# A change to a kernel

A Trainium2 kernel in Tile. Each change is traced through the code before it is run; then its result is given, and at the end why.

## The inputs

From the reference program:

~~~python
D_MODEL = 1024
BATCH = 1
SEQ = 1024
DEPTH = 2
GRID_W = 64
CTX_LEN = 256
HEAD_DIM = 64
RWKV_HEADS = 6
GQA_Q_HEADS = 6
GQA_KV_HEADS = 2
GQA_REP = GQA_Q_HEADS // GQA_KV_HEADS
NA_HEADS = 4
RWKV_W = RWKV_HEADS * HEAD_DIM
GQA_W = GQA_Q_HEADS * HEAD_DIM
GQA_KV_W = GQA_KV_HEADS * HEAD_DIM
NA_W = NA_HEADS * HEAD_DIM
D_MIX = RWKV_W + GQA_W + NA_W
DECAY_RANK = 32
ICLR_RANK = 32
RWKV_CONV_W = 3 * RWKV_W + 2 * DECAY_RANK + 2 * ICLR_RANK
RWKV_SPLIT = (RWKV_W, 2 * RWKV_W, 3 * RWKV_W, 3 * RWKV_W + 2 * DECAY_RANK)
_SPLIT_SIZES = (RWKV_CONV_W, RWKV_W, GQA_W, GQA_KV_W, GQA_KV_W, GQA_W, NA_W, NA_W, NA_W, NA_W)
D_IN = sum(_SPLIT_SIZES)
SPLIT_POINTS = tuple(int(s) for s in np.cumsum(_SPLIT_SIZES)[:-1])
Q_BLOCK = 128
NA_WIN_ROWS = 8
NA_WIN_COLS = 16
ROPE_THETA = 10000.0
DEEPNORM_ALPHA = (2 * DEPTH) ** 0.25
DEEPNORM_BETA = (8 * DEPTH) ** -0.25
LN_EPS = 1e-5
RMS_EPS = 1e-6
GN_EPS = 64e-5
kernel_name = 'hymba_style_rwkv7_gqa_natten_dit'
def setup_inputs(seed: int = 0) -> dict:
    key = jax.random.key(seed)
    ks = jax.random.split(key, 24)
    def n(k, shape):
        return jax.random.normal(k, shape, jnp.float32)
    inv_d = D_MODEL ** -0.5
    return {
        'x': n(ks[0], (BATCH, SEQ, D_MODEL)),
        'c': n(ks[1], (BATCH, D_MODEL)),
        'ctx': n(ks[2], (BATCH, CTX_LEN, D_MODEL)),
        'c_ctx': n(ks[3], (D_MODEL,)),
        'w_mod': n(ks[4], (DEPTH, D_MODEL, 3 * D_MODEL)) * (0.5 * inv_d),
        'b_mod': 0.01 * n(ks[5], (DEPTH, 3 * D_MODEL)),
        'w_in': n(ks[6], (DEPTH, D_MODEL, D_IN)) * inv_d,
        'w_out': n(ks[7], (DEPTH, D_MIX, D_MODEL)) * (DEEPNORM_BETA * D_MIX ** -0.5),
        'rwkv_conv': jnp.array([0.25, 0.5, 0.25], jnp.float32)[None, :, None]
                     + 0.05 * n(ks[8], (DEPTH, 3, RWKV_CONV_W)),
        'decay_w0': n(ks[9], (DEPTH, 2, RWKV_W)),
        'decay_w2': 0.1 * n(ks[10], (DEPTH, 2, DECAY_RANK, RWKV_W)),
        'iclr_a0': 0.5 * n(ks[11], (DEPTH, 2, RWKV_W)),
        'iclr_a2': 0.1 * n(ks[12], (DEPTH, 2, ICLR_RANK, RWKV_W)),
        'rwkv_k_k': 0.85 + 0.05 * n(ks[13], (DEPTH, RWKV_W)),
        'rwkv_k_a': 1.0 + 0.05 * n(ks[14], (DEPTH, RWKV_W)),
        'rwkv_r_k': 0.1 * n(ks[15], (DEPTH, RWKV_HEADS, HEAD_DIM)),
        'rwkv_gn_g': 1.0 + 0.05 * n(ks[16], (DEPTH, RWKV_W)),
        'rwkv_gn_b': 0.01 * n(ks[17], (DEPTH, RWKV_W)),
        'gqa_q_norm': 1.0 + 0.05 * n(ks[18], (DEPTH, HEAD_DIM)),
        'gqa_k_norm': 1.0 + 0.05 * n(ks[19], (DEPTH, HEAD_DIM)),
        'na_rpb': 0.1 * n(ks[20], (DEPTH, NA_HEADS, 2 * NA_WIN_ROWS - 1, 2 * NA_WIN_COLS - 1)),
        'ln_g': 1.0 + 0.05 * n(ks[21], (DEPTH, D_MODEL)),
        'ln_b': 0.01 * n(ks[22], (DEPTH, D_MODEL)),
    }
def setup_inputs(seed=0):
    import zlib
    import numpy as np
    out = dict(_drawn_inputs(seed))
    spreads = {}
    factors = {'ctx': 8.0,
     'c_ctx': 5.728,
     'b_mod': 8.0,
     'decay_w2': 8.0,
     'iclr_a0': 3.971,
     'iclr_a2': 4.967,
     'rwkv_k_k': 29.394,
     'rwkv_k_a': 8.0,
     'rwkv_r_k': 2.894,
     'rwkv_gn_g': 8.0,
     'rwkv_gn_b': 64.0,
     'gqa_q_norm': 8.0,
     'gqa_k_norm': 8.0,
     'na_rpb': 64.0,
     'ln_b': 3.888}
    for name, (base, spread) in spreads.items():
        noise = np.random.default_rng([zlib.crc32(name.encode()), seed]).standard_normal(out[name].shape)
        drawn = base * np.exp(spread * noise) if base else spread * noise
        out[name] = __import__('jax').numpy.asarray(drawn.astype(out[name].dtype))
    for name, factor in factors.items():
        out[name] = (out[name] * factor).astype(out[name].dtype)
    return out
~~~

## The kernel

This version passes the check below. Parts that the changes do not touch are left out, as marked.

~~~python
from contextlib import ExitStack
import numpy as np
import concourse.bass as bass
import concourse.tile as tile
from concourse import mybir
F32 = mybir.dt.float32
F32R = mybir.dt.float32r
AF = mybir.ActivationFunctionType
ALU = mybir.AluOpType
AX = mybir.AxisListType
PSUM = bass.MemoryType.PSUM
DRAM = bass.MemoryType.DRAM
D = 1024
T = 1280
# ... lines 15 to 34 left out
def body(tc, a):
    nc = tc.nc
    st = ExitStack()
    const = st.enter_context(tc.tile_pool(name="const", bufs=1))
# ... lines 39 to 152 left out
        with tc.high_priority(offset=200):
            return sw, wp, load()
    def layer_proj(l, hd, fw, lay, mid):
# ... lines 156 to 161 left out
        lay.update(lowrank(l, const, s2.enter_context(tc.tile_pool(name=f"aw{l}", bufs=1, reuse_waits="tile"))))
# ... lines 163 to 390 left out
    def h_first(hd):
        sw, wp, load = first_weights(0, later=True)
        with ExitStack() as es:
            wq = es.enter_context(tc.tile_pool(name="wm", bufs=3, reuse_waits="tile"))
            xp = es.enter_context(tc.tile_pool(name="xs", bufs=3, reuse_waits="tile"))
            es.enter_context(tc.tile_pool(name="pn", bufs=4, space=PSUM))
# ... lines 397 to 430 left out
    def lowrank(l, pool, apool):
        zw = [pool.tile([98, 384], F32R, tag=f"zw{d}", name=f"zw{d}") for d in range(2)]
        aw = [apool.tile([96, 384], F32R, tag=f"aw{d}", name=f"aw{d}") for d in range(2)]
        with tc.tile_pool(name=f"lr{l}", bufs=2) as lp:
# ... lines 435 to 447 left out
        return dict(zw=zw, aw=aw)
# ... lines 449 to 452 left out
    NW = T // 128
# ... lines 454 to 457 left out
    def rwkv(l, lay):
# ... lines 459 to 488 left out
        mark = {}
        def behind(ins, eng):
            if eng in mark:
                follow(ins, mark[eng])
        def wave_pre(w):
            dc = r2.tile([128, 2, 4, 3], F32, tag="dc", name="dc", bufs=4)
            prep[w] = dict(dc=dc, d=[], g=[])
            for d in range(2):
                t0 = 128 * wave_block(w, d)
                need_r = not (last and t0 < TC)
                ld = {}
                for nm, ix in (("r", 0), ("kk", 1), ("kd", 2 + d), ("bd", 4 + d)):
                    if nm == "r" and not need_r:
                        continue
                    t = r3.tile([128, 3, 128], F32, tag="ld" + nm, name="ld" + nm, bufs=2 if nm == "r" else 1)
                    nc.sync.dma_start(out=t, in_=rw_d[ix, :, :, t0:t0 + 128].rearrange("c p t -> p c t"))
                    ld[nm] = t
                ps = pa.tile([128, 384], F32, tag="pp", name="psz")
                zs = r2.tile([98, 128], F32R, tag="zs", name="zs")
                nc.gpsimd.dma_start(out=zs, in_=zs_d[d, :, t0:t0 + 128])
                nc.tensor.matmul(out=ps, lhsT=zs, rhs=zw[d], start=True, stop=True)
                th = r3.tile([128, 384], F32, tag="th", name="th")
                nc.scalar.activation(out=th, in_=ps, func=AF.Tanh, scale=0.5)
                nc.vector.tensor_scalar(out=th, in0=th, scalar1=1.0, scalar2=None, op0=ALU.add)
                cu = pa.tile([128, 3, 4, 32], F32, tag="pp", name="pcu")
                for c in range(3):
                    nc.tensor.matmul(out=cu[:, c], lhsT=th[:, 128 * c:128 * c + 128], rhs=tri[:, d], start=True, stop=True)
                lp = r2.tile([128, 3, 4, 33], F32, tag="lp", name="lp")
                iv = r3.tile([128, 3, 4, 32], F32, tag="iv", name="iv")
                o = 1 - d
                nc.gpsimd.memset(lp[:, :, :, 32 * d:32 * d + 1], 1.0)
                nc.scalar.activation(out=lp[:, :, :, o:o + 32], in_=cu, func=AF.Exp, scale=-0.5 * EM05)
                nc.scalar.activation(out=iv, in_=cu, func=AF.Exp, scale=0.5 * EM05)
                nc.scalar.copy(dc[:, d], lp[:, :, :, 32 * o:32 * o + 1].rearrange("p c j o -> p (j o) c"))
                kb = r2.tile([128, 3, 4, 64], F32, tag="kb", name="kb", bufs=2)
                v4 = lambda t: t.rearrange("p c (j t) -> p c j t", t=32)
                nc.vector.tensor_tensor(out=kb[:, :, :, 32 * d:32 * d + 32], in0=v4(ld["kd"]), in1=iv, op=ALU.mult)
                nc.gpsimd.tensor_tensor(out=kb[:, :, :, 32 - 32 * d:64 - 32 * d], in0=v4(ld["bd"]), in1=iv, op=ALU.mult)
                g = G[(2 * w + d) % 6]
                for p in range(2):
                    rs_ = slice(64 * p, 64 * p + 64)
                    gv = g[rs_, :, :, p, :].rearrange("q j c f -> q c j f")
                    nc.gpsimd.memset(g[64 - 64 * p:128 - 64 * p, :, :, p, 0:64 if need_r else 32], 0.0)
                    nc.gpsimd.tensor_tensor(out=gv[:, :, :, 0:32], in0=v4(ld["kk"])[rs_], in1=lp[rs_, :, :, d:d + 32], op=ALU.mult)
                    if need_r:
                        nc.gpsimd.tensor_tensor(out=gv[:, :, :, 32:64], in0=v4(ld["r"])[rs_], in1=lp[rs_, :, :, o:o + 32], op=ALU.mult)
                prep[w]["g"].append(g)
                prep[w]["d"].append((kb, 64 if need_r else 32))
        def wave_low(w):
            for d in range(2):
                for p in range(2):
                    q = QSA[d][p]
                    nc.sync.dma_start(out=ls_d[w % 2, q:q + 32], in_=prep[w]["g"][d][q:q + 32, :, :, p, 0:32])
            for d in range(2):
                for p in range(2):
                    q = QSA[d][p]
                    for b in range(2):
                        ln = 64 * d + 24 * (1 - p) + 12 * b
                        nc.sync.dma_start(out=lin[ln:ln + 12], in_=ls_d[w % 2, q + 16 * b:q + 16 * b + 16, :, :, 16 * b:16 * b + 16].rearrange("i j c t -> (j c) i t"))
        def wave_gram(w):
            for d in range(2):
                g, kb = prep[w]["g"][d], prep[w]["d"][d][0]
                nr = prep[w]["d"][d][1]
                for h in range(2):
                    gt = pa.tile([128, 3, 2, 64], F32, tag="pp", name="gt")
                    for c in range(3):
                        for i in range(2):
                            nc.tensor.matmul(out=gt[64 * i:64 * i + 64, c, :, :nr], lhsT=kb[:, c, 2 * h + i, :], rhs=g[:, 2 * h + i, c, :, :nr],
                                             start=True, stop=True, tile_position=(0, 64 * i))
                    for i in range(2):
                        rs_ = slice(64 * i, 64 * i + 64)
                        for p in range(2):
                            nc.vector.tensor_tensor(out=g[64 - 64 * p:128 - 64 * p, 2 * h + i, :, p, :nr], in0=gt[rs_, :, p, :nr],
                                                    in1=msk[rs_, d, :nr].unsqueeze(1).to_broadcast([64, 3, nr]), op=ALU.mult)
        def wave_kt(w):
            prep[w]["s"] = S[2 * w % 4:2 * w % 4 + 2]
            for d in range(2):
                g, kb = prep[w]["s"][d], prep[w]["d"][d][0]
                for h in range(2):
                    kt = pa.tile([128, 3, 128], F32, tag="pp", name="kt")
                    for c in range(3):
                        nc.tensor.transpose(kt[:, c, :], kb[:, c, 2 * h:2 * h + 2, :].rearrange("q j f -> q (j f)"), ident)
                    for p in range(2):
                        os_ = slice(64 - 64 * p, 128 - 64 * p)
                        for j in range(2):
                            nc.scalar.copy(g[os_, 2 * h + j, :, p, :], kt[64 * j:64 * j + 64, :, 64 * p:64 * p + 64])
        def wave_inv(w):
            nn = r2.tile([128, 16, 16], F32, tag="nn", name="nn")
            behind(nc.vector.tensor_copy(nn[0:64], lin[0:64].rearrange("p i t -> p t i")), "v")
            behind(nc.vector.tensor_copy(nn[64:128], lin[64:128]), "v")
            e = r2.tile([128, 16, 16], F32, tag="e", name="e")
            nc.gpsimd.memset(e, 0.0)
            nc.gpsimd.memset(e.rearrange("p i t -> p (i t)")[:, 0:256:17], 1.0)
            tmp_ = r2.tile([128, 64], F32, tag="tmp", name="tmp")
            for j in range(15):
                n = 15 - j
                tmp = tmp_[:, 0:n * (j + 1)].rearrange("p (n k) -> p n k", k=j + 1)
                nc.vector.tensor_tensor(out=tmp, in0=nn[:, j + 1:, j:j + 1].to_broadcast([128, n, j + 1]),
                                        in1=e[:, j:j + 1, :j + 1].to_broadcast([128, n, j + 1]), op=ALU.mult)
                nc.vector.tensor_tensor(out=e[:, j + 1:, :j + 1], in0=e[:, j + 1:, :j + 1], in1=tmp, op=ALU.subtract)
            ee = r2.tile([128, 16, 2, 16], F32, tag="nn", name="ee")
            for d in range(2):
                ls_ = slice(64 * d, 64 * d + 64)
                nc.vector.tensor_copy(ee[ls_, :, 1 - d, :], e[ls_].rearrange("p i t -> p t i"))
                nc.scalar.copy(ee[ls_, :, d, :], e[ls_])
            for d in range(2):
                for p in range(2):
                    q = QSA[d][p]
                    for b in range(2):
                        ln = 64 * d + 24 * (1 - p) + 12 * b
                        nc.sync.dma_start(
                            out=inv_d[w % 2, q + 16 * b:q + 16 * b + 16, :, :, 16 * b:16 * b + 16].rearrange("i x c t -> c (i x) t"),
                            in_=ee[ln:ln + 12].rearrange("p i x t -> p (i x) t"))
            di = r2.tile([128, 2, 4, 3, 32], F32, tag="di", name="di")
            nc.sync.dma_start(out=di.rearrange("p x j c t -> p x (j c) t"), in_=inv_d[w % 2])
            prep[w]["di"] = di
        def wave_merge(w):
            gs, di = prep[w]["g"], prep[w]["di"]
            po = di[:, 0]
            tt = r2.tile([128, 4, 3, 32], F32, tag="tt", name="tt", bufs=2)
            for x_, lhs in enumerate((None, po)):
                mg = pa.tile([128, 4, 3, 32], F32, tag="pp", name="mg")
                for j in range(4):
                    for c in range(3):
                        for d in range(2):
                            for p in range(2):
                                q = QSA[d][p]
                                nc.tensor.matmul(out=mg[q:q + 32, j, c, :], lhsT=(gs[d][q:q + 32, j, c, p, 0:32] if lhs is None else lhs[q:q + 32, j, c, :]),
                                                 rhs=di[q:q + 32, x_, j, c, :], start=True, stop=True, tile_position=(q, q))
                if lhs is None:
                    nc.vector.tensor_tensor(out=po, in0=mg, in1=omk.unsqueeze(1).unsqueeze(1).to_broadcast([128, 4, 3, 32]), op=ALU.mult)
# ... lines 620 to 626 stand in the diff
            if not (last and w < 2):
                yst = r2.tile([128, 4, 3, 64], F32, tag="yst", name="yst")
            for j in range(4):
                s = 4 * w + j
                x, xn = X[s % NX], X[(s + 1) % NX]
                jc = (j, 3 - j)
                for d in range(2):
                    t0 = 128 * wave_block(w, d) + 32 * jc[d]
                    for p in range(2):
                        q, qs = QV[d][p], QSA[d][p]
                        nc.sync.dma_start(out=x[q:q + 32, d, :, p, :],
                                          in_=vt_d[t0:t0 + 32, :].rearrange("t (c e v) -> t c e v", c=3, e=2)[:, :, p, :])
                        ms = nc.gpsimd.memset(x[qs:qs + 32, d, :, p, :], 0.0)
                for c in range(3):
                    for d in range(2):
                        for p in range(2):
                            q = QSA[d][p]
                            nc.tensor.matmul(out=rs[q:q + 32, c, :], lhsT=gs[d][:, jc[d], c, p, 0:32], rhs=x[:, d, c, p, :],
                                             start=True, stop=True, tile_position=(0, q))
                rsb = r2.tile([128, 3, 64], F32, tag="rsb", name="rsb")
                nc.scalar.copy(rsb, rs)
                for f in pend:
                    f()
                pend.clear()
                for c in range(3):
                    for d in range(2):
                        for p in range(2):
                            q = QSA[d][p]
                            nc.tensor.matmul(out=sa[q:q + 32, c, :], lhsT=tt[q:q + 32, jc[d], c, :], rhs=rsb[q:q + 32, c, :],
                                             start=True, stop=True, tile_position=(q, q))
                for d in range(2):
                    for p in range(2):
                        q = QSA[d][p]
                        eng = nc.scalar.copy if (d, p) != (1, 1) else nc.vector.tensor_copy
                        eng(x[q:q + 32, d, :, p, :], sa[q:q + 32])
                for d in range(2):
                    for c in range(3):
                        for p in range(2):
                            nc.tensor.matmul(out=z[64 * p:64 * p + 64, d, c, :], lhsT=ss[d][:, jc[d], c, p, :], rhs=x[:, d, c, p, :],
                                             start=True, stop=True, tile_position=(0, 64 * p))
                if s < 4 * NW - 1:
# ... lines 668 to 677 stand in the diff
        def out_step(w, j, x, jc, gs, yst):
            y = pa.tile([128, 3, 64], F32, tag="pp", name="py")
            for c in range(3):
                for d in range(2):
                    for p in range(2):
                        q = QSA[d][p]
                        nc.tensor.matmul(out=y[q:q + 32, c, :], lhsT=gs[d][:, jc[d], c, p, 32:64], rhs=x[:, d, c, p, :],
                                         start=True, stop=True, tile_position=(0, q))
            nc.scalar.copy(yst[:, j], y)
            if j == 3:
                for d in range(2):
                    for p in range(2):
                        q = QSA[d][p]
                        nc.sync.dma_start(out=y_d[d, 128 * w:128 * w + 128, :][:, 192 * p:192 * p + 192].rearrange("(j t) f -> t j f", t=32),
                                          in_=yst[q:q + 32].rearrange("t j c v -> t j (c v)"))
        def dcj(v, j):
            return bass.AP(tensor=v.tensor, offset=v.offset, ap=[v.ap[0], [21 - 6 * j, 2], [1, 3], [0, 64]])
        hv = lambda t: t.rearrange("p h v -> p (h v)")
        def out_load(b, odd):
            t4 = ("th", "iv") if odd else ("ldkd", "ldbd")
            if odd:
                y, yb = r3.tile([128, 6, 64], F32, tag="ldkk", name="yo", bufs=1), r2.tile([128, 6, 64], F32, tag="lp", name="yo")
            else:
                y, yb = (r3.tile([128, 6, 64], F32, tag="ldr", name="yo", bufs=2) for _ in range(2))
            bv, gt = (r3.tile([128, 3, 128], F32, tag=t, name="go", bufs=1) for t in t4)
            ts_ = slice(128 * b, 128 * b + 128)
            nc.sync.dma_start(out=hv(y), in_=y_d[0, ts_, :])
            for j in range(4):
                st_ = (7 if b < 2 else 47) - 4 * b - j
                nc.sync.dma_start(out=hv(yb)[32 * j:32 * j + 32], in_=y_d[1, 32 * st_:32 * st_ + 32, :])
            nc.sync.dma_start(out=bv, in_=rw_d[6, :, :, ts_].rearrange("c p t -> p c t"))
            nc.sync.dma_start(out=gt, in_=gate_d[0:3, :, ts_].rearrange("c p t -> p c t"))
            return ts_, y, yb, bv, gt
        def out_block(ts_, y, yb, bv, gt):
            behind(nc.gpsimd.tensor_tensor(out=y, in0=y, in1=yb, op=ALU.add), "g")
            sm = r3.tile([128, 2, 6], F32, tag="sm", name="sm")
            behind(nc.vector.tensor_reduce(out=sm[:, 0], in_=y, op=ALU.add, axis=AX.X), "v")
            nc.vector.tensor_scalar(out=sm[:, 0], in0=sm[:, 0], scalar1=-1.0 / 64, scalar2=None, op0=ALU.mult)
            nc.vector.tensor_tensor(out=y, in0=y, in1=sm[:, 0].unsqueeze(2).to_broadcast([128, 6, 64]), op=ALU.add)
            nc.scalar.activation(out=yb, in_=y, func=AF.Square)
            nc.vector.tensor_reduce(out=sm[:, 1], in_=yb, op=ALU.add, axis=AX.X)
            nc.vector.tensor_scalar(out=sm[:, 1], in0=sm[:, 1], scalar1=1.0 / 64, scalar2=GN_EPS, op0=ALU.mult, op1=ALU.add)
            nc.gpsimd.tensor_tensor(out=sm[:, 1], in0=sm[:, 1], in1=nhalf[:, 0:1].to_broadcast([128, 6]), op=ALU.pow)
            nc.vector.tensor_tensor(out=yb.rearrange("p (c e) v -> p e c v", e=2), in0=y.rearrange("p (e c) v -> p e c v", e=2),
                                    in1=sm[:, 1].rearrange("p (e c) -> p e c", e=2).unsqueeze(3).to_broadcast([128, 2, 3, 64]), op=ALU.mult)
            ps = pa.tile([128, 3, 128], F32, tag="pp", name="pso")
            for c in range(3):
                nc.tensor.transpose(ps[:, c], hv(yb)[:, 128 * c:128 * c + 128], ident)
            for c in range(3):
                nc.scalar.activation(out=y.rearrange("p (c e) v -> p c (e v)", e=2)[:, c], in_=ps[:, c], func=AF.Identity,
                                     scale=pp[:, l, PC_GG + c:PC_GG + c + 1], bias=pp[:, l, PC_GB + c:PC_GB + c + 1])
            ybc = y.rearrange("p (c e) v -> p c (e v)", e=2)
# ... lines 730 to 747 stand in the diff
                    loaded.append(out_load(waiting.pop(0), i))
        for f in pend:
            f()
        for f in loaded:
            out_block(*f)
        es.close()
    def attention(l):
        last = l == DEPTH - 1
        lo = TC if last else 0
        es = ExitStack()
        kw = dict(side="right", reuse_waits="tile")
        ap1 = es.enter_context(tc.tile_pool(name=f"at{l}", bufs=1, **kw))
        ap2 = es.enter_context(tc.tile_pool(name=f"au{l}", bufs=2, **kw))
        pst = es.enter_context(tc.tile_pool(name=f"pst{l}", bufs=2, space=PSUM, side="right"))
        py = es.enter_context(tc.tile_pool(name=f"py{l}", bufs=1, space=PSUM, side="right"))
        wn = es.enter_context(tc.tile_pool(name=f"wn{l}", bufs=1, **kw))
        ms = mod_spread(((1, 2),) if last else ((0, 2), (1, 1), (1, 0)), wn, pst)
        onec = ap1.tile([128, 32], F32, tag="onec", name="onec")
        nc.vector.memset(onec, 1.0)
        nl = [0]
        k2s = [ap1.tile([65, T], F32R, tag=f"k2{i}", name=f"k2{i}") for i in range(2)]
        for z in k2s:
            nc.vector.tensor_scalar(out=z[64:65, :], in0=ident[64:65, 0:64].unsqueeze(2).to_broadcast([1, 64, 20]), scalar1=0.0, scalar2=1.0, op0=ALU.mult, op1=ALU.add)
        nk = [0]
        def dup(src, c0=0):
            nl[0] += 1
            sg_ = ap2.tile([128, T], F32, tag="k1", name="stg") if nl[0] == 2 else ap2.tile([128, T], F32, tag="stg", name="stg", bufs=1)
            eng = nc.scalar if nl[0] <= 2 else nc.sync
            for i in range(2):
                eng.dma_start(out=sg_[64 * i:64 * i + 64, c0:], in_=src[:, c0:])
            return sg_
        def load_k(h):
            sg_ = dup(k_d[h])
            k1 = ap2.tile([128, T], F32R, tag="k1", name="k1")
            k2 = k2s[nk[0] % 2]
            nk[0] += 1
            nc.scalar.copy(k1, sg_)
            nc.gpsimd.tensor_tensor(out=k2[0:64, :], in0=sg_[0:64, :], in1=k1[0:64, :], op=ALU.subtract)
            return k1, k2
        def load_q(h):
            sg_ = dup(q_d[h], lo)
            q1 = ap2.tile([128, T], F32R, tag="q1", name="q1")
            q2 = ap2.tile([65, T], F32R, tag="q2", name="q2")
            nc.scalar.copy(q1[:, lo:], sg_[:, lo:])
            nc.scalar.copy(q2[0:64, lo:], q1[0:64, lo:])
            nc.gpsimd.tensor_tensor(out=q1[64:128, lo:], in0=sg_[64:128, lo:], in1=q1[64:128, lo:], op=ALU.subtract)
            return q1, q2
        def load_v(src, col):
            v = ap2.tile([128, 10, 64], F32, tag="v", name="v")
            nc.sync.dma_start(out=v, in_=src[:, :, col:col + 64].rearrange("j p c -> p j c"))
            return v
        def pair_max(q, k, jobs, nq, bias):
            nm = ap2.tile([128, 8], F32, tag="nm", name="nm")
            for i, job in enumerate(jobs):
                q0 = job["q0"]
                for qt in range(nq // 128):
                    qc = q0 + 128 * qt
                    pcs = job["parts"](qt)
                    mx = ap2.tile([128, 4], F32, tag="mx", name="mx", bufs=4)
                    for n_, (c0, o, bcol) in enumerate(pcs):
                        sp_ = pst.tile([128, 512], F32, tag="sm", name="sm", bufs=2)
                        nc.tensor.matmul(out=sp_[:, :o], lhsT=q[0][:, qc:qc + 128], rhs=k[0][:, c0:c0 + o], start=True, stop=True)
                        if bcol is None:
                            nc.vector.tensor_reduce(out=mx[:, n_:n_ + 1], in_=sp_[:, :o], op=ALU.max, axis=AX.X)
                        else:
                            nc.vector.tensor_tensor_reduce(out=sp_[:, :o], in0=sp_[:, :o], in1=bias[0][:, bcol:bcol + o], scale=1.0, scalar=-3.0e38,
                                                           op0=ALU.add, op1=ALU.max, accum_out=mx[:, n_:n_ + 1])
                        if n_ == len(pcs) - 1:
                            nc.vector.tensor_reduce(out=nm[:, 4 * i + qt:4 * i + qt + 1], in_=mx[:, :len(pcs)], op=ALU.max, axis=AX.X, negate=True)
                        yield
            for i, job in enumerate(jobs):
                q0 = job["q0"]
                mt = pst.tile([128, 512], F32, tag="sm", name="mt", bufs=2)
                for qt in range(nq // 128):
                    nc.tensor.matmul(out=mt[64:65, 128 * qt:128 * qt + 128], lhsT=nm[:, 4 * i + qt:4 * i + qt + 1], rhs=ident, start=True, stop=True, tile_position=(0, 64))
                nc.scalar.copy(q[1][64:65, q0:q0 + nq], mt[64:65, :nq])
                yield
        def pair_main(q, k, v, jobs, nq, och, bias, end):
            gt = ap2.tile([128, 512], F32, tag="gt", name="gtl")
            ct, cr = divmod(och, 128)
# ... lines 828 to 839 left out
            def weigh(stop=False):
                lanes = [[], []]
                for x_ in range(max(len(u[3]) for u in todo)):
                    for i, first, pt, tiles in todo:
                        t, cc, _ = tiles[x_]
# ... lines 845 to 860 left out
                todo.clear()
                after.clear()
# ... lines 863 to 949 left out
        def job(q0, steps, parts):
            return dict(q0=q0, steps=steps, parts=parts)
# ... lines 952 to 991 left out
        while True:
# ... lines 993 to 999 left out
            if cur is not None:
# ... lines 1001 to 1004 left out
                for i, _ in enumerate(pair_main(*cur, nxt is None)):
# ... lines 1006 to 1009 left out
                    if n_it >= 20 and n_it % 3 == 0:
                        next(ms, None)
# ... lines 1012 to 1014 left out
            if mg is not None:
                for _ in mg:
# ... lines 1017 to 1022 left out
        for _ in ms:
# ... lines 1024 to 1037 left out
    def out_proj(l, so, ow, x_src, x_dst, hd):
# ... lines 1039 to 1191 left out
        for _ in nm:
# ... lines 1193 to 1197 left out
    with tc.tile_pool(name="zt", bufs=1) as ztp:
# ... lines 1199 to 1250 left out
    same = (i // 32) == (j // 32)
# ... lines 1252 to 1256 left out
    of, ob = (ii >= 16) & (t < 16), (ii < 16) & (t >= 16)
# ... lines 1258 to 1288 left out
~~~

## The check

Each version is built for the chip and then run in the instruction-level simulator with its race detector on. The run must end, and the outputs must be finite and agree with the reference within bounds. A version can fail by a data race, a semaphore race, a deadlock, NaN or inf, wrong values, a read of memory that it has not written, or a refusal by the build. The simulator fills memory that was never written with NaN and refuses most reads of bytes that still belong to an earlier tile. Tile gives a tile its slot at its first write; tiles of one tag take their slots in the order in which the code first writes them, while other ready work may be reordered; a deadlock over slots is found when the kernel is built. The race detector takes semaphore waits and drains, with what follows from them, as order. Queue order serves between TensorE's matmuls and transposes, except in the row-tile case below; on another engine it does not order a compute instruction's write after an earlier compute instruction's read, whatever the distance. It also counts as data races, when nothing orders them, two engines on one PSUM bank and 32-partition quadrant, reads included; two matmuls from different row tiles of one tiling mode into one bank and quadrant; and two Pool instructions in which different Q7 cores both read or both write the same 16 partitions, the cores being counted from each operand's start partition. A wait on an engine's compute instruction covers its earlier compute instructions. Most reads of SBUF or PSUM bytes last written under another tensor's name are refused, padding included.

## Change 1, to the kernel above

~~~diff
--- before.py
+++ after.py
@@ -620,7 +620,7 @@
                 else:
                     nc.vector.tensor_tensor(out=tt, in0=mg, in1=di[:, 1], op=ALU.subtract)
             prep[w]["tt"] = tt
-        def wave_chain(w):
+        def wave_chain(w, between):
             pr = prep.pop(w)
             gs, ss, dc, tt = pr["g"], pr["s"], pr["dc"], pr["tt"]
             yst = None
@@ -668,10 +668,12 @@
                     for p in range(2):
                         o = slice(64 * p, 64 * p + 64)
                         up = nc.vector.tensor_tensor(out=xn[o, :, :, p, :], in0=z[o], in1=dcj(dc[o, 0, j], j), op=ALU.mult)
-                    if j == 1:
-                        mark.update(v=up, g=ms)
+                    mark.update(v=up, g=ms)
                 if yst is not None:
                     pend.append(lambda j=j, x=x, jc=jc: out_step(w, j, x, jc, gs, yst))
+                for f, v in between[j]:
+                    if v < NW:
+                        f(v)
             for f in pend:
                 f()
             pend.clear()
@@ -730,18 +732,21 @@
             nc.gpsimd.tensor_tensor(out=ybc, in0=ybc, in1=bv, op=ALU.add)
             nc.vector.tensor_tensor(out=ybc, in0=ybc, in1=gt, op=ALU.mult)
             nc.sync.dma_start(out=yg_d[0:3, :, ts_].rearrange("c p t -> p c t"), in_=ybc)
-        stages = dict(p=wave_pre, g=wave_gram, l=wave_low, i=wave_inv, k=wave_kt, m=wave_merge)
         waiting, loaded = [], []
-        for w in range(-3, NW):
-            if w >= 0:
-                wave_chain(w)
+        for w in range(2):
+            wave_pre(w)
+            wave_gram(w)
+            wave_low(w)
+            if w == 0:
+                wave_inv(w)
+                wave_kt(w)
+        wave_merge(0)
+        for w in range(NW):
+            n1, n2 = w + 1, w + 2
+            wave_chain(w, (((wave_inv, n1), (wave_kt, n1)), ((wave_pre, n2),), ((wave_gram, n2), (wave_low, n2)), ((wave_merge, n1),)))
             for f in loaded:
                 out_block(*f)
             loaded = []
-            for c in "ikpglm":
-                v = w + (2 if c in "ikm" else 3)
-                if 0 <= v < NW:
-                    stages[c](v)
             waiting += (11 - w, w) if w > 5 else (0, 1) if w == 1 and not last else ()
             for i in range(2 if w > 5 else 1):
                 if waiting:
~~~

### Trace

1. The diff, hunk by hunk.
 - Hunk 1: `wave_chain` gains `between`, a four-entry tuple of (function, wave) lists.
 - Hunk 2: `mark.update(v=up, g=ms)` runs at every j that passes `if s < 4 * NW - 1`, not only at j = 1. After the `pend.append`, the loop calls `f(v)` for the entries of `between[j]` with v < NW. This places `wave_inv`, `wave_kt`, `wave_pre`, `wave_gram`, `wave_low` and `wave_merge` inside the chain.
 - Hunk 3: the driver loop from -3 becomes a prologue for waves 0 and 1 plus `for w in range(NW)`. Stage distances change from +2/+3 to +1/+2. Touched: `G[(2 * w + d) % 6]`, `S[2 * w % 4:...]`, `lin`, tags `kb`, `dc`, `tt`, `di`, `ld*`, `th`, `iv`, `lp`, and PSUM tag `pp`. The `out_load`/`out_block` lines are kept, but their position relative to the stages changes.

2. Marks. Does `behind` see an undefined or wrong instruction? In the prologue `mark` is empty, so `wave_inv(0)` gets no edge. In chain 0 at j = 0, s = 0 < 39, so `up` and `ms` exist before `between[0]` runs `wave_inv(1)`. At w = 9, j = 3, s = 39 skips the update and the j = 2 mark remains. `follow` is in left-out lines. Each mark names an instruction already emitted, so this closes for program order.

3. G. Wave w uses `G[(2w + d) % 6]`, which is w mod 3. Chain 0 at j = 1 runs `wave_pre(2)`, which writes G[4], G[5], while chain 0 reads G[0], G[1] and wave 1 holds G[2], G[3]. In chain 1, `wave_pre(3)` writes G[0], G[1]. Their last readers are the `out_step` calls of wave 0, which the end of chain 0 flushes through `for f in pend: f()`. This closes.

4. S. `wave_kt(w + 1)` takes the pair (w + 1) mod 2. Chain 0 reads S[0:2], and `wave_kt(1)` writes S[2:4]. In chain 1, `wave_kt(2)` writes S[0:2], last read by the `z` matmuls of chain 0, which come earlier. This closes.

5. `kb` has bufs=2 and each wave takes both slots. Can `wave_pre(w + 2)` take them before `wave_kt(w + 1)` has read them? `between[0]` holds `(wave_kt, n1)` and `between[1]` holds `(wave_pre, n2)`, so the last reader precedes. In the prologue `wave_kt(0)` precedes `wave_pre(1)`, and `wave_kt(1)` comes at j = 0 of chain 0. This closes.

6. `lin` is a single buffer. `wave_low(0)`, `wave_inv(0)`, `wave_low(1)` stand in the prologue; then `wave_inv(1)` at j = 0 and `wave_low(2)` at j = 2. Each write follows the previous read. `dc` has four slots with waves w, w + 1 and w + 2 live. `tt` has two: chain w holds one, and `wave_merge(w + 1)` at j = 3 takes the one of wave w - 1. `prep[w + 1]["tt"]` is set before chain w + 1 pops it. These close.

7. `between` filter. At w = 8, n2 = 10 is skipped and n1 = 9 runs. At w = 9 nothing runs. `wave_pre` covers waves 0 to 9 once each. No missing wave and no double write.

8. Shared `ld*` slots. `out_load(b, 0)` takes `y` and `yb` under tag "ldr" (bufs=2, both slots), `bv` under "ldkd" (bufs=1) and `gt` under "ldbd" (bufs=1). `wave_pre` takes the same tags: `tag="ld" + nm`, `bufs=2 if nm == "r" else 1`. Can a `wave_pre` now stand between an `out_load` and its `out_block`?
 - Before: at iteration w the order was `wave_chain(w)`, `out_block` of the loaded blocks, the stages including `wave_pre(w + 3)`, then `out_load`. Only a chain, which used none of the `ld*` tags, stood between load and block.
 - After: `out_load` ends iteration w, `wave_chain(w + 1)` contains `wave_pre(w + 3)` at j = 1, and only then comes `out_block`.

9. Trips, layer 0 (`last` false). At w = 0 nothing is waiting. At w = 1, `waiting += (0, 1)` and `range(1)` gives `out_load(0, 0)`; its DMAs fill both "ldr" slots, "ldkd" and "ldbd". At w = 2, `wave_chain(2, ...)` reaches j = 1 and runs `wave_pre(4)`, as 4 < 10. Its `nc.sync.dma_start(out=t, in_=rw_d[...])` is the first write of a new "ldkd" tile. The one slot belongs to `bv` until `nc.gpsimd.tensor_tensor(out=ybc, in0=ybc, in1=bv, op=ALU.add)` has run, in `out_block`, which is emitted after chain 2. The same holds for "ldbd" with `gt`.

10. Is a later-emitted reader enough for a deadlock, given that ready work may be reordered? `out_block` could be pulled forward if nothing in it depended on `wave_pre(4)`. Its PSUM tile `ps = pa.tile([128, 3, 128], F32, tag="pp", name="pso")` must be tested. In chain 2 the tiles of "pp" from `wave_pre(4)` on are first written in code order: psz(4), pcu(4), then after j = 2 `gt` of `wave_gram(4)`, later `mg` of `wave_merge(3)`, with `py` tiles between, and only after the chain pso of `out_block`.
 - The first write of pso therefore comes after the first write of `gt` of `wave_gram(4)`.
 - That `gt` matmul has `lhsT=kb[:, c, 2 * h + i, :]` of wave 4.
 - That `kb` half is written by `nc.vector.tensor_tensor(out=kb[...], in0=v4(ld["kd"]), in1=iv, op=ALU.mult)`, which needs the "ldkd" DMA of `wave_pre(4)`.
 - That DMA needs the slot of `bv`, freed only after the `ybc` add.
 - `ybc` is a view of `y`, which the `nc.scalar.activation(... in_=ps[:, c], func=AF.Identity ...)` calls write first, reading pso.
 So pso waits for `gt`, `gt` for `kb`, `kb` for "ldkd", and "ldkd" for pso. The cycle holds whatever the number of "pp" buffers, as it rests on order within the tag and not on count.

11. Could another slot break it? "ldkd" is given `bufs=1` in both places, so none is free. The "ldr" path gives a second cycle: wave 4's `ld["r"]` (`need_r` is true whenever `last` is false) needs `y` or `yb` back, and both are held by the same `out_block`. In layer 1 a similar crossing occurs at w = 6: `out_load(5, 0)` and `out_load(6, 1)`, then `wave_pre(9)` in chain 7. Layer 0 meets the fault first.

12. Weighing. The G, S, `kb`, `lin`, `tt` and mark changes close by program order. The moved `wave_pre` inside `wave_chain` crosses the held "ldkd"/"ldbd"/"ldr" slots, and steps 9 and 10 give a closed circle at w = 2 of layer 0 that no reordering allowed by the tag rule escapes. Slots are assigned when the kernel is built, so the forecast is that the build's scheduling stops with a deadlock over slots before any value is computed.

Verdict before the run: it deadlocks (chance of passing: 4 in 100).

### Result

The version deadlocked.

~~~text
DeadlockException: Deadlock detected!
Tile lp_4833 (needed by I-4835, InstMemset from kernel.py::519) is waiting for a slot of tag 'lp' (without tag= or offset=, a tile's tag is its name) of pool 'rx0' (bufs=1); all of that tag's slots are held by lp_4799.
Tile ldkd_4784 (needed by I-4785, InstDMACopy from kernel.py::504) is waiting for a slot of tag 'ldkd' (without tag= or offset=, a tile's tag is its name) of pool 'ry0' (bufs=1); all of that tag's slots are held by go_4567.
Tile ldbd_4786 (needed by I-4787, InstDMACopy from kernel.py::504) is waiting for a slot of tag 'ldbd' (without tag= or offset=, a tile's tag is its name) of pool 'ry0' (bufs=1); all of that tag's slots are held by go_4568.
Tile ldr_4780 (needed by I-4781, InstDMACopy from kernel.py::504) is waiting for a slot of tag 'ldr' (without tag= or offset=, a tile's tag is its name) of pool 'ry0' (bufs=2); all of that tag's slots are held by yo_4565, yo_4566.
Tile zs_5433 (needed by I-5434, InstDMACopy from kernel.py::508) is waiting for a slot of tag 'zs' (without tag= or offset=, a tile's tag is its name) of pool 'rx0' (bufs=1); all of that tag's slots are held by zs_5399.
Tile ldkk_5392 (needed by I-5393, InstDMACopy from kernel.py::504) is waiting for a slot of tag 'ldkk' (without tag= or offset=, a tile's tag is its name) of pool 'ry0' (bufs=1); all of that tag's slots are held by ldkk_4816.
Tile e_5841 (needed by I-5842, InstMemset from kernel.py::580) is waiting for a slot of tag 'e' (without tag= or offset=, a tile's tag is its name) of pool 'rx0' (bufs=1); all of that tag's slots are held by e_5242.
If the tiles on a line above must be live at the same time, raise bufs= for their tag or give some of them another tag.
  line 1289, in kernel: with tile.TileContext(nc, schedule_with_timeline_sim=True) as tc:
~~~

## Trying a fix

Steps 8 to 10 found it: `go_4567` and `go_4568` are `bv` and `gt`, `yo_4565` and `yo_4566` are `y` and `yb`, held for a later `out_block`, while the line 504 loads in the moved `wave_pre` need them. Each block must be consumed before the next chain.

~~~diff
--- before.py
+++ after.py
@@ -745,11 +745,11 @@
             n1, n2 = w + 1, w + 2
             wave_chain(w, (((wave_inv, n1), (wave_kt, n1)), ((wave_pre, n2),), ((wave_gram, n2), (wave_low, n2)), ((wave_merge, n1),)))
-            for f in loaded:
-                out_block(*f)
-            loaded = []
             waiting += (11 - w, w) if w > 5 else (0, 1) if w == 1 and not last else ()
             for i in range(2 if w > 5 else 1):
                 if waiting:
                     loaded.append(out_load(waiting.pop(0), i))
+            for f in loaded:
+                out_block(*f)
+            loaded = []
         for f in pend:
             f()
~~~

`out_block` now precedes the next chain, so its "pp" tile comes before those of the next `wave_pre`, and "ldr", "ldkd" and "ldbd" come free; "th", "iv", "ldkk" and "lp" of the odd block do too. No count grows. From w = 6 two blocks are loaded together, but under different tags, and "sm" is used in turn. The remaining risk is a race or ordering fault in the interleaved stages that the deadlock hid; program order shows none. Chance of passing: 86 in 100.

The patched version passed the check.

The run confirms that no slot deadlock remains and that the interleaved stages pass the check; the patched version was not run on a chip. It cures the order and keeps the stages in the chain, but gives up the chain step that could stand between `out_load` and `out_block`. "Each block must be consumed before the next chain" is too strong: by the printed code, consuming it before `((wave_pre, n2),)` at j = 1 is enough to open this circle. The last `for f in loaded` now finds an empty list.

## Why change 1 failed

The rule that decides the case is the check's: Tile gives a tile its slot at its first write, and tiles of one tag are first written in code order. It closes the circle through "pp", a link that follows from the printed code and not from the message. Before the change, `out_block` was written ahead of the `wave_pre` that followed the chain, and the chain between load and block took none of the "ld" tags.

On a chip. The build stops while the instructions are being ordered, so no program exists and nothing reaches a chip.

The trace in hindsight. Step 10 decided it, on step 9's trip at w = 2, and the holders of "ldkd" and "ldbd" in the message are the tiles those steps predicted. Step 11's "ldr" crossing is confirmed too. Step 2 rested on left-out lines for `follow`. Step 11's layer 1 crossing, `wave_pre(9)` in chain 7, was not reached in the failing run; the patched version lacks it, since `out_block` now comes before chain 7 begins.

To carry over. When a stage is moved into a loop body, check for each tag it shares with tiles loaded earlier whether their consumer is written before or after it. If after, see whether data or the order within another shared tag, here "pp", makes that consumer wait for the moved stage.
